# A change to a kernel

A Trainium2 kernel in raw Bass. Each change is traced through the code before it is run; then its result is given, and at the end why.

## The inputs

From the reference program:

~~~python
D_MODEL = 1024
BATCH = 1
SEQ = 1024
DEPTH = 1
DEC_BATCH = 8
DEC_SEQ = 16
PAST_LEN = 1024
CHUNK = 64
N_HEADS = 8
HEAD_DIM = 64
ATTN_W = N_HEADS * HEAD_DIM
N_IDX_HEADS = 8
IDX_DIM = 64
TOPK_MAX = 256
CONV_CH = 512
CONV_K = 31
FFN_HIDDEN = -(-8 * D_MODEL // (3 * 256)) * 256
NUM_BUCKETS = 32
MAX_DISTANCE = 128
Q_BLOCK = 128
EPS = 1e-6
NEG = -1e30
IN_SIZES = (ATTN_W, ATTN_W, ATTN_W, N_IDX_HEADS * IDX_DIM, IDX_DIM, N_IDX_HEADS, 2 * CONV_CH, D_MODEL, D_MODEL)
IN_COLS = 3 * ATTN_W + N_IDX_HEADS * IDX_DIM + IDX_DIM + N_IDX_HEADS + 2 * CONV_CH + 2 * D_MODEL
kernel_name = "hybrid_dsa_conformer_stream_step"
_drawn_inputs = setup_inputs
def setup_inputs(seed: int = 0) -> dict:
    key = jax.random.key(seed)
    ks = jax.random.split(key, 26)
    f32 = jnp.float32
    def nrm(k, shape, scale):
        return jax.random.normal(k, shape, f32) * scale
    def gain(k, shape):
        return 1.0 + 0.05 * jax.random.normal(k, shape, f32)
    return {
        "x_prompt": nrm(ks[0], (BATCH, SEQ, D_MODEL), 1.0),
        "x_sample": nrm(ks[1], (DEC_BATCH, DEC_SEQ, D_MODEL), 1.0),
        "cache_k": nrm(ks[2], (DEPTH, DEC_BATCH, PAST_LEN, N_HEADS, HEAD_DIM), 1.0),
        "cache_v": nrm(ks[3], (DEPTH, DEC_BATCH, PAST_LEN, N_HEADS, HEAD_DIM), 1.0),
        "cache_idx_k": nrm(ks[4], (DEPTH, DEC_BATCH, PAST_LEN, IDX_DIM), 1.0),
        "state_conv": nrm(ks[5], (DEPTH, DEC_BATCH, CONV_K - 1, CONV_CH), 0.5),
        "rel_bias": nrm(ks[6], (NUM_BUCKETS, N_HEADS), 0.5),
        "norm_mix_g": gain(ks[7], (DEPTH, D_MODEL)),
        "w_in": nrm(ks[8], (DEPTH, D_MODEL, IN_COLS), D_MODEL ** -0.5),
        "q_norm_g": gain(ks[9], (DEPTH, HEAD_DIM)),
        "k_norm_g": gain(ks[10], (DEPTH, HEAD_DIM)),
        "idx_k_norm_g": gain(ks[11], (DEPTH, IDX_DIM)),
        "conv_dw_w": nrm(ks[12], (DEPTH, CONV_K, 1, CONV_CH), CONV_K ** -0.5),
        "conv_dw_b": nrm(ks[13], (DEPTH, CONV_CH), 0.02),
        "conv_ln_g": gain(ks[14], (DEPTH, CONV_CH)),
        "conv_ln_b": nrm(ks[15], (DEPTH, CONV_CH), 0.02),
        "w_conv_out": nrm(ks[16], (DEPTH, CONV_CH, D_MODEL), CONV_CH ** -0.5),
        "w_attn_out": nrm(ks[17], (DEPTH, ATTN_W, D_MODEL), ATTN_W ** -0.5),
        "w_out": nrm(ks[18], (DEPTH, D_MODEL, D_MODEL), D_MODEL ** -0.5),
        "norm_ffn_g": gain(ks[19], (DEPTH, D_MODEL)),
        "w_ffn_gate": nrm(ks[20], (DEPTH, D_MODEL, FFN_HIDDEN), D_MODEL ** -0.5),
        "w_ffn_up": nrm(ks[21], (DEPTH, D_MODEL, FFN_HIDDEN), D_MODEL ** -0.5),
        "w_ffn_down": nrm(ks[22], (DEPTH, FFN_HIDDEN, D_MODEL), FFN_HIDDEN ** -0.5),
    }
def setup_inputs(seed=0):
    import zlib
    import numpy as np
    out = dict(_drawn_inputs(seed))
    spreads = {}
    factors = {'q_norm_g': 8.0, 'conv_dw_b': 4.082, 'conv_ln_g': 2.869, 'conv_ln_b': 7.909}
    for name, (base, spread) in spreads.items():
        noise = np.random.default_rng([zlib.crc32(name.encode()), seed]).standard_normal(out[name].shape)
        drawn = base * np.exp(spread * noise) if base else spread * noise
        out[name] = __import__('jax').numpy.asarray(drawn.astype(out[name].dtype))
    for name, factor in factors.items():
        out[name] = (out[name] * factor).astype(out[name].dtype)
    return out
~~~

## The kernel

This version passes the check below. Parts that the changes do not touch are left out, as marked.

~~~python
import math
from contextlib import ExitStack
import itertools
import numpy as np
import concourse.bass as bass
from concourse import mybir
F32 = mybir.dt.float32
F32R = mybir.dt.float32r
I32 = mybir.dt.int32
U16 = mybir.dt.uint16
U8 = mybir.dt.uint8
ALU = mybir.AluOpType
ACT = mybir.ActivationFunctionType
AX = mybir.AxisListType
P = 128
D = 1024
NP = 1024
NS, QS = 8, 16
PAST = 1024
NTOK = NP + NS * QS
NT = NTOK // P
PB = NP // P
G = 384
NG = NTOK // G
H, HD = 8, 64
HP = H // 2
AW = H * HD
CH = 512
CT = CH // P
CK = 31
HIST = CK - 1
# ... lines 32 to 39 left out
LS = PAST + NS * QS
# ... lines 41 to 44 left out
UP = HIST + NP
US = HIST + QS
NSEL = PB - 1
UW = UP + NS * US
SLAB = 53184
CONVO = 17088
# ... lines 51 to 65 left out
class Chain:
    def __init__(self, eng, sem):
        self.eng, self.sem, self.n, self.base, self.i, self.per = eng, sem, 0, 0, None, 0
    def add(self, ins):
        ins.then_inc(self.sem, 1)
        self.n += 1
    def loop(self, i, per):
        self.base, self.n, self.i, self.per = self.base + self.n, 0, i, per
# ... lines 74 to 76 left out
    def wait(self, but=0):
        at = self.base + self.n - but
        self.eng.wait_ge(self.sem, at if self.i is None else self.i * self.per + at)
    def link(self, ins):
        self.add(ins)
        self.wait()
def build(nc, A, O):
    with ExitStack() as ctx:
        sbuf0 = -(-nc.sbuf_base // 32) * 32
        ps = ctx.enter_context(nc.psum_tensor("ps", [P, 8 * 512], F32))
        def sem(name):
            return ctx.enter_context(nc.semaphore(name))
        at = [0]
        bufs = [0]
        def take(n, off=None):
            if off is None:
                off = at[0]
                at[0] += n
            return place(n, off, F32)
# ... lines 96 to 101 left out
        def bank(b, n=512, w=1):
            return ps[:, 512 * b:512 * (b + w - 1) + n]
# ... lines 104 to 113 left out
        delta = take(QS)
# ... lines 115 to 119 left out
        iwS = small[:, 64:72]
# ... lines 121 to 138 left out
        hT = take(KD * NTOK).rearrange("p (t k c) -> p t k c", t=NT, k=KD)
# ... lines 140 to 144 left out
        scoreS = take(LS)
        uT = take(CT * UW).rearrange("p (j t) -> p j t", j=CT)
        o_w = at[0]
        iqT = take(HP * NTOK, o_q).rearrange("p (c t) -> p c t", c=HP)
        wiq = take(KD * IDXC, o_k).rearrange("p (k c) -> p k c", k=KD)
        xb = take(3 * D, o_w).rearrange("p (s d) -> p s d", s=3)
        hb = take(3 * D, o_w + 3 * D).rearrange("p (s d) -> p s d", s=3)
        o = o_w + 6 * D
        ikcT = take(4 * PAST, o_w + 8 * PAST).rearrange("p (s t) -> p s t", s=4)
        o += 6 * PAST
        ikT = take(NTOK, o)
        o += NTOK
        rl = take(2 * LS, o_w + CONVO + NTOK).rearrange("p (s t) -> p s t", s=2)
# ... lines 158 to 174 stand in the diff
        o = o_gmix + 3 * LS // 4
        thr = place(NSEL, o, I32)
        flip = place(NSEL, o + 8, I32)
        cnt = take(NSEL, o + 16)
        rest = take(NSEL, o + 24)
# ... lines 180 to 182 left out
        assert NSEL <= 8 and o + 50 <= o_gmix + D
        signs = place(LS, o_gmix + LS // 2, U8)
        thrf = thr.bitcast(F32)
        hhi = take_r(KD * NTOK, o_w).rearrange("p (t k c) -> p t k c", t=NT, k=KD)
        hlo = take_r(KD * NTOK, o_h).rearrange("p (t k c) -> p t k c", t=NT, k=KD)
# ... lines 188 to 212 left out
        NLOG = (PB - 2) * H
# ... lines 214 to 329 left out
        def S(name):
            if name not in s:
                s[name] = sem(name)
            return s[name]
        block = ctx.enter_context(nc.Block())
        def tok(t, n=P):
            return bass.ds(t * n, n)
# ... lines 337 to 339 left out
        before = {10: 0, 13: 1, 16: 2, 19: 3, 22: 4, 25: 5, 27: 6, 29: 7}
# ... lines 341 to 364 left out
        def step(i, kind):
# ... lines 366 to 374 left out
        NSIGN = 2
        signed = list(enumerate(select))[NSEL - NSIGN:]
        def qkv_bank(q):
            f, t = divmod(q, NT)
# ... lines 379 to 385 left out
            return 7 * c + at + 1 if m == 0 else 14 * m + 2 * at + c + 1
        def activated(i, what, c):
            at = ("22", "11", "12", "21").index(what)
            return 4 * c + at + 1 if i == 0 else 8 * i + 2 * at + c + 1
        def multiplied(i, what, c):
# ... lines 391 to 396 stand in the diff
        @block.sync
        def _(sp):
            def const(dst, src):
                sp.dma_start(dst, src).then_inc(S("const_in"), 16)
            sp.dma_start(ident, A["ident"]).then_inc(S("first_in"), 16)
            sp.dma_start(gmix, A["norm_mix_g"].partition_broadcast(P)).then_inc(S("first_in"), 16)
            for j in range(3):
                sp.dma_start(xb[:, j], A["x"][tok(j), :]).then_inc(S(f"x_in{j}"), 16)
# ... lines 405 to 411 left out
            const(delta, A["delta"])
# ... lines 413 to 418 left out
                const(st[0:120, c], A["state"][120 * c:120 * c + 120, :])
            with sp.Fori(1, NG) as i:
                for j in range(3):
                    sp.wait_ge(S("h_made"), i * 3 + j - 2)
                    sp.dma_start(xb[:, j], A["x"][tok(i * 3 + j), :]).then_inc(S(f"x_in{j}"), 16)
# ... lines 424 to 431 stand in the diff
            sp.dma_start(A["iw_scr"], iwN[:, NT - 1]).then_inc(S("iw_out"), 16)
            sp.wait_ge(S("iw_out"), 16)
            for h in range(H):
                sp.dma_start(iwS[h * QS:(h + 1) * QS, :],
                             A["iw_scr"].rearrange("(s q) h -> h q s", q=QS)[h],
# ... lines 437 to 454 stand in the diff
            for m in range(4, 12):
                sp.wait_ge(S("col_done"), NG * (m - 3))
                col_in(m // 4, m % 4)
            so = O["conv_sample"].rearrange("(s t) c -> s t c", s=NS)
            sp.dma_start(so[:, 0:HIST - QS], A["state"].rearrange("(s t) c -> s t c", s=NS)[:, QS:HIST])\
                .then_inc(S("out_state"), 16)
            sp.wait_ge(S("uo_made"), 2)
            sp.dma_start(so[:, HIST - QS:HIST], uo).then_inc(S("out_state"), 16)
            sp.dma_start(O["conv_prompt"], ut[0:HIST]).then_inc(S("out_state"), 16)
            for t in range(12, NCOL):
                sp.wait_ge(S("col_done"), NG * (t - 3))
                col_in(t // 4, t % 4)
                if t == NCOL - 4:
                    sp.wait_ge(S("mask_made"), 1)
                    sp.dma_start(A["mask_scr"], scoreS).then_inc(S("mask_out"), 16)
            sp.wait_ge(S("col_done"), NG * NCOL)
# ... lines 471 to 490 left out
            for h in range(H):
                r = slice(h * QS, (h + 1) * QS)
                sp.dma_start(biasS[r, PAST - P:PAST], skewed(h)[0:QS, 0:P]).then_inc(S("near_in"), 16)
# ... lines 494 to 510 left out
            def mask_in(st_):
                if st_ >= 2:
                    sp.wait_ge(S("biased"), unit_s[st_ - 2] + 1)
                sp.dma_start(maskS[st_ % 2], A["mask_scr"][st_ * QS:(st_ + 1) * QS].unsqueeze(0)
                             .to_broadcast([H, QS, LS])).then_inc(S(f"maskS_in{st_ % 2}"), 16)
# ... lines 516 to 557 left out
            for t in range(2):
                sp.dma_start(xs[:, t], A["x"][tok(t), :]).then_inc(S(f"x_in{t}"), 16)
# ... lines 560 to 585 left out
            def down_in(n):
# ... lines 587 to 593 left out
                sp.dma_start(fraw[n % 4], f_scr[ct][:, tok(g, G)]).then_inc(S(f"tile_in{n % 4}"), 16)
# ... lines 595 to 606 left out
            def y_out(g):
                for tt in range(3):
                    sp.wait_ge(S("y_made"), g * 6 + tt * 2 + 2)
                    sp.dma_start(O["y"][tok(g * 3 + tt), :], ys[:, tt]).then_inc(S(f"y_out{tt}"), 16)
# ... lines 611 to 617 left out
            sp.wait_ge(S("ik_out"), 16)
# ... lines 619 to 623 left out
        def _(pe):
            mm = nc.tensor.matmul
# ... lines 626 to 630 left out
            def turn_h(i):
                for j in range(3):
                    pe.wait_ge(S("h_made"), i * 3 + j + 1)
                    if i:
                        pe.wait_ge(S("hT_made"), (i * 3 + j - 2) * 2)
                        pe.wait_ge(S("h_high"), x_high(i - 1, j))
# ... lines 637 to 640 left out
            def indexer(i):
                for p, c in enumerate(blocks):
                    if not (i == 0 and p < 2):
                        pe.wait_ge(S("iq_made"), i * NIB + p - 1)
                    if p == 0:
                        pe.wait_ge(S("h_split"), 3 * i + NIQ + 3 if i else 3 + 1)
                    dst = bank(6 + (i * NIB + p) % 2, G) if c < HP else bank(6 + (i * NIB + p) % 2, G)[0:72]
                    for k in range(KD):
                        if i == 0 and p == 1:
                            pe.wait_ge(S("h_split"), 3 + 1 + k + 1)
# ... lines 651 to 657 left out
                    if p == 1 and i + 1 == NG:
                        pe.wait_ge(S("iq_made"), i * NIB + 1)
                        pe.wait_ge(S("hT_made"), 2 * NT)
                        pe.wait_ge(S("h_high"), x_high(i, 2))
# ... lines 662 to 664 left out
                        l.then_inc(S("ik_turned"), 1)
            turn_h(0)
            pe.wait_ge(S("wiq_in"), 64)
            mm(bank(7, RN)[0:H], relb[0:NB], onehot[0:NB]).then_inc(S("bias_done"), 1)
# ... lines 669 to 672 left out
            for c in range(2):
                for j in range(CT):
                    l = nc.tensor.transpose(bank(c)[:, j * P:j * P + 120], st[0:120, c, j * P:(j + 1) * P],
                                            ident[0:120, 0:120])
            l.then_inc(S("state_turned"), 1)
            pe.wait_ge(S("iq_made"), NG * NIB)
            pe.wait_ge(S("ikn_made"), 2)
            for t in range(NT):
# ... lines 681 to 737 stand in the diff
            for j in range(CT):
                nc.tensor.transpose(bank(6)[:, j * P:(j + 1) * P], us[:, j], ident)
            for j in range(CT):
                l = nc.tensor.transpose(bank(7)[0:HIST, j * P:(j + 1) * P], uT[:, j, NP:NP + HIST], ident)
            l.then_inc(S("u_turned"), 1)
            for m in range(2, 4):
                columns(2, m)
            with pe.Fori(3, NCOL // 4) as i:
                for m in range(4):
                    columns(i, m)
            pe.wait_ge(S("col_evac"), NG * NCOL)
# ... lines 749 to 785 left out
            def layer_sums(k, c):
                if k == 0:
                    pe.wait_ge(S("conv_made"), CT)
                    if c:
                        pe.wait_ge(S("d_made"), CT * c)
                else:
# ... lines 792 to 794 left out
                    else:
                        pe.wait_ge(S("d_made"), CT * NG)
# ... lines 797 to 802 left out
            def logits(i, p):
                b, c = pairs[p]
                L = (b + 1) * P
# ... lines 806 to 839 left out
            def weighted(i, p):
# ... lines 841 to 844 left out
                if step(i - 2, "sample") is not None:
                    pe.wait_ge(S("pT_made"), unit_s[step(i - 2, "sample")] + 1)
# ... lines 847 to 985 left out
        def _(act):
# ... lines 987 to 993 left out
            def turned_h(i):
                for j in range(3):
                    act.wait_ge(S("h_turned"), i * 3 + j + 1)
                    for c in range(2):
                        ac(hT[:, i * 3 + j:i * 3 + j + 1, 4 * c:4 * c + 4],
                           bank(2 * j + c).rearrange("p (o k t) -> p o k t", o=1, k=4), ACT.Copy).then_inc(S("hT_made"), 1)
                    if i >= 2:
                        act.wait_ge(S("iq_done"), (i - 1) * (HP + 1))
                    ac(xhi[i % 2][:, j], bank(2 * j, w=2).rearrange("p (k t) -> p k t", k=KD), ACT.Copy)\
                        .then_inc(S("h_high"), 1)
            def weights_high():
                act.wait_ge(S("wiq_in"), 64)
                ac(wikwhi, wikw, ACT.Copy).then_inc(S("h_high"), 1)
                for k in range(KD):
                    ac(wiqhi[:, k], wiq[:, k], ACT.Copy).then_inc(S("h_high"), 1)
# ... lines 1009 to 1011 left out
            for i in range(NG):
                if i + 1 < NG:
                    x_squares(i + 1)
                for p, c in enumerate(blocks):
# ... lines 1016 to 1020 left out
                    l.then_inc(S("iq_made"), 1)
                    if p == 1 and i + 1 < NG:
                        turned_h(i + 1)
                    if p == 1 and i + 1 == NG:
                        act.wait_ge(S("ik_turned"), 1)
                        ac(ikwN[:, 0:5], bank(2, 360).rearrange("p (t c) -> p t c", c=72), ACT.Copy)\
                            .then_inc(S("ikwN_made"), 1)
                        ac(ikwN[:, 5:9], bank(3, 288).rearrange("p (t c) -> p t c", c=72), ACT.Copy)\
                            .then_inc(S("ikwN_made"), 1)
            act.wait_ge(S("state_turned"), 1)
            for c in range(2):
                ac(uT[:, :, UP:].rearrange("p j (s t) -> p j s t", s=NS)[:, :, 4 * c:4 * c + 4, 0:HIST],
                   bank(c).rearrange("p (j t) -> p j t", j=CT)[:, :, 0:120].rearrange("p j (s t) -> p j s t", s=4),
                   ACT.Copy).then_inc(S("state_made"), 1)
            act.wait_ge(S("ik_turned"), 2)
# ... lines 1036 to 1073 stand in the diff
                    ac(signs[:, 0:L], sc, ACT.Sign, scale=-1.0, bias=thrf[:, n:n + 1], accum_out=cnt[:, n:n + 1])\
                        .then_inc(S("signs_made"), 1)
            def columns(t, glu):
                i, m = divmod(t, 4)
                e = m % 2
                if glu and t >= 2:
# ... lines 1080 to 1088 stand in the diff
                        l = ac(gb[:, e, tok(c, G)], bank(3 * (1 - e) + c, G), ACT.Sigmoid)
                    l.then_inc(S("col_evac"), 1)
                if not glu:
                    act.wait_ge(S("col_evac"), (t + 1) * NG)
                    act.dma_start(A["gate_scr"][bass.ds(t - NGLU, 1)].rearrange("o p t -> p (o t)"), gb[:, e])\
                        .then_inc(S(f"rows_out{e}"), 16)
            def qkv_high(f):
                act.wait_ge(S(f"wqkv_in{f % 2}"), 16 * (f // 2 + 1))
                ac(wqhi[f], wraw_[f], ACT.Copy).then_inc(S("qkv_high"), 1)
            for t in range(NCOL):
                columns(t, t < NGLU)
                if t == NGLU + 1:
                    act.wait_ge(S("u_turned"), 1)
                    ac(uo, bank(6), ACT.Copy).then_inc(S("uo_made"), 1)
                    ac(ut[0:HIST], bank(7)[0:HIST], ACT.Copy).then_inc(S("uo_made"), 1)
# ... lines 1104 to 1127 left out
            def turned(q):
                f, t = divmod(q, NT)
                act.wait_ge(S("qk_turned"), q + 1)
                if f < 2:
                    act.dma_start(O["k"][tok(t), HW * f:HW * f + HW], qn[:, q % 3]).then_inc(S(f"k_out{q % 3}"), 16)
                dst = (kT if f < 2 else qT)[:, 2 * (f % 2):2 * (f % 2) + 2, tok(t)]
                src = bank(4 + q % 3, HW).rearrange("p (c t) -> p c t", c=2)
                if f < 2:
                    ac(dst, src, ACT.Copy).then_inc(S("turn_made"), 1)
                else:
                    ac(dst, src, ACT.Copy, scale=qg).then_inc(S("turn_made"), 1)
            def values(t):
                act.wait_ge(S("qkv_done"), 5 * NT + t + 1)
                ac(vN[:, t, 0:HW], qkv_bank(4 * NT + t), ACT.Copy).then_inc(S("vN_low"), 1)
                ac(vN[:, t, HW:AW], qkv_bank(5 * NT + t), ACT.Copy).then_inc(S("vN_made"), 1)
                act.wait_ge(S("vN_low"), t + 1)
                act.wait_ge(S("vN_made"), t + 1)
                act.dma_start(O["v"][tok(t), :], vN[:, t]).then_inc(S(f"v_out{t % 3}"), 16)
            act.wait_ge(S("mask_made"), NSEL)
# ... lines 1147 to 1160 left out
            def layer_norm(k, c):
                if k == 0:
                    act.wait_ge(S("d_made"), CT * (c + 1))
                    if c >= 2:
                        act.wait_ge(S("sqsum_done"), c - 1)
                    ac(sqc[:, c % 2], cT[:, :, tok(c, G)], ACT.Square).then_inc(S("sq_made"), 1)
                else:
                    act.wait_ge(S("mask_out"), 16)
                    act.wait_ge(S("sqsum_done"), c + 1)
                    ac(std[:, tok(c, G)], bank(6, G), ACT.Copy).then_inc(S("std_made"), 1)
# ... lines 1171 to 1306 left out
            def first_product(m, c):
# ... lines 1308 to 1313 left out
                ac(p1t[c] if m % 2 else hidden_block(0, c, 0), bank(4 * c, TH), ACT.Copy).then_inc(S("p1_made"), 1)
# ... lines 1315 to 1351 left out
            for n in range(NG * FT):
# ... lines 1353 to 1359 left out
                ac(fhi[n % 4], fraw[n % 4], ACT.Copy).then_inc(S("w_high"), 1)
                ac(wdhi[n % 4], wdraw[n % 4], ACT.Copy).then_inc(S("w_high"), 1)
        @block.vector
        def _(dve):
            ve = nc.vector
            def low(lo, x, hi):
                return ve.tensor_tensor(lo, x, hi.bitcast(F32), ALU.subtract)
# ... lines 1367 to 1375 left out
            def x_low(i):
                for j in range(3):
                    dve.wait_ge(S("h_high"), x_high(i, j))
                    low(xlo[i % 2][:, j], hT[:, i * 3 + j], xhi[i % 2][:, j]).then_inc(S("h_split"), 1)
# ... lines 1380 to 1383 left out
            ve.tensor_scalar(brow[0:H], bank(7, RN)[0:H], bfar[0:H], None, ALU.subtract).then_inc(S("brow_made"), 1)
            dve.wait_ge(S("h_high"), 3 + 1)
            low(wikwlo, wikw, wikwhi).then_inc(S("h_split"), 1)
            for k in range(KD):
                dve.wait_ge(S("h_high"), 3 + 1 + k + 1)
                low(wiqlo[:, k], wiq[:, k], wiqhi[:, k]).then_inc(S("h_split"), 1)
# ... lines 1390 to 1393 left out
            ve.tensor_scalar(iwN, ikwN[:, :, HD:72], ISC, None, ALU.mult).then_inc(S("iw_made"), 1)
            ch.link(ve.tensor_tensor(ikn[:, :, 0:HD], ikwN[:, :, 0:HD], ikwN[:, :, 0:HD], ALU.mult))
            ve.tensor_reduce(ssq[:, 0:NT], ikn[:, :, 0:HD], AX.X, ALU.add).then_inc(S("ssik_made"), 1)
            dve.wait_ge(S("rik_made"), 1)
            ch.link(ve.tensor_tensor(ikwN[:, :, 0:HD], ikwN[:, :, 0:HD],
                                     rsq[:, 0:NT].unsqueeze(2).to_broadcast([P, NT, HD]), ALU.mult))
            for c in range(2):
                ve.tensor_tensor(ikn[:, :, 64 * c:64 * c + 64], ikwN[:, :, 0:HD],
                                 ikg.unsqueeze(1).to_broadcast([P, NT, HD]), ALU.mult).then_inc(S("ikn_made"), 1)
            dve.wait_ge(S("iq_done"), NG * NIB)
            ch.add(ve.memset(uT[:, :, 0:HIST], 0.0))
            n = 0
            dve.wait_ge(S("iw_made"), 1)
            for b in range(2, PB):
                L = (b + 1) * P
                if b == 4:
# ... lines 1410 to 1416 stand in the diff
                    w = iwN[:, b, h:h + 1]
                    if h == 0:
                        l = ve.tensor_scalar(score[b], rl[:, n % 2, 0:L], w, None, ALU.mult)
                    else:
                        dve.wait_ge(S("term_added"), n)
# ... lines 1422 to 1430 stand in the diff
                        ch.wait(1)
                    ch.add(ve.tensor_scalar(hits[j % 2][:, 0:L], sc, thrf[:, n:n + 1], None, op, ALU.add,
                                            accum_out=cnt[:, n:n + 1]))
                ch.wait()
            tiles = list(enumerate(select))
# ... lines 1436 to 1442 stand in the diff
                count(ALU.is_ge, tiles[own])
                value = -1.0 if bit == 31 else float(1 << bit)
                ch.add(ve.tensor_scalar(flip[:, own], cnt[:, own], float(TOPK), value, ALU.is_lt, ALU.mult))
                dve.wait_ge(S("signs_made"), NSIGN * (32 - bit))
                ch.link(ve.tensor_tensor(diff, cnt[:, other], kvec, ALU.subtract))
                ch.link(ve.tensor_scalar(flip[:, other], diff, 0.0, value, ALU.is_gt, ALU.mult))
# ... lines 1449 to 1455 left out
            dve.wait_ge(S("u_made"), 2 * CT)
# ... lines 1457 to 1467 left out
            for i, n in enumerate([NSEL - 1] + list(range(NSEL - 1))):
                sc, L = select[n]
# ... lines 1470 to 1476 left out
                ve.scalar_tensor_tensor(sc, hit[:, 0:L], NEG, sc, ALU.mult, ALU.add).then_inc(S("mask_made"), 1)
            dve.wait_ge(S("u_turned"), 1)
            dve.wait_ge(S("u_made"), 2 * CT)
            dve.wait_ge(S("mask_out"), 16)
            def conv_tap(j, d):
# ... lines 1482 to 1488 left out
                ch.wait()
# ... lines 1490 to 1493 left out
            def qkv_low(f):
                dve.wait_ge(S("qkv_high"), f + 1)
                low(wqlo[f], wraw_[f], wqhi[f]).then_inc(S("qkv_split"), 1)
# ... lines 1497 to 1510 left out
            def less_mean(c):
                dve.wait_ge(S("csum_done"), c + 1)
                for j in range(CT):
                    ve.scalar_tensor_tensor(cT[:, j, tok(c, G)], bank(6, G), -1.0 / CH, cT[:, j, tok(c, G)],
                                            ALU.mult, ALU.add).then_inc(S("d_made"), 1)
            def over_std(j):
# ... lines 1517 to 1519 left out
                else:
                    ve.tensor_tensor(cT[:, j - NG], cT[:, j - NG], std, ALU.mult).then_inc(S("dn_made"), 1)
            def normalize(unit):
# ... lines 1523 to 1526 left out
                ve.tensor_scalar(p, p, rc[:, e:e + 1], None, ALU.mult).then_inc(S("p_made"), 1)
            def bias_max(dst, src, add, e, start):
                return ve.tensor_tensor_reduce(dst, src, add, -1.0, start, ALU.add, ALU.min, nmx[:, e:e + 1])
            def diagonal(st_):
# ... lines 1531 to 1535 left out
                for par in range(2):
                    r = slice(64 * par, 64 * par + 64)
                    t = slice(NP + st_ * QS, NP + (st_ + 1) * QS)
                    ve.tensor_copy(q[r, :, QS * par:QS * par + QS], qT[r, :, t]).then_inc(S("qbd_made"), 1)
            def biased(unit):
                kind, n, u = unit
                dve.wait_ge(S("qk_done"), u + 1)
                if kind == "sample":
                    if n:
                        dve.wait_ge(S("p_turned"), unit_s[n - 1] + 1)
                    else:
                        dve.wait_ge(S("dn_made"), CT)
# ... lines 1548 to 1551 left out
                e, L = n % 4, (b + 1) * P
# ... lines 1553 to 1826 left out
            for n in range(NG * FT):
                dve.wait_ge(S("w_high"), NPROD * NMAT + 2 * n + 1)
                low(flo[n % 4], fraw[n % 4], fhi[n % 4]).then_inc(S("w_split"), 1)
                dve.wait_ge(S("w_high"), NPROD * NMAT + 2 * n + 2)
                low(wdlo[n % 4], wdraw[n % 4], wdhi[n % 4]).then_inc(S("w_split"), 1)
# ... lines 1832 to 1835 left out
        def _(pool):
            gp = nc.gpsimd
# ... lines 1838 to 1843 left out
            ch.wait()
            def norm_group(i):
                for j in range(3):
                    pool.wait_ge(S("ss_made"), i * 3 + j + 1)
                    ch.link(gp.tensor_tensor(ms[:, j:j + 1], ss[:, j:j + 1], per_d, ALU.mult))
                    ch.link(gp.tensor_tensor(ms[:, j:j + 1], ms[:, j:j + 1], epsc, ALU.add))
                    gp.tensor_tensor(rstd[:, j:j + 1], ms[:, j:j + 1], mhalf[:, 0:1], ALU.pow)\
# ... lines 1851 to 1853 left out
                ch.loop(i - 1, 6)
                norm_group(i)
            ch.done(NG - 1)
            pool.wait_ge(S("const_in"), 16 * NCONST)
            ch.link(gp.tensor_scalar(qg, qg, HD ** -0.5, 0.0, ALU.mult, ALU.add))
# ... lines 1859 to 1877 stand in the diff
                if t < NGLU and t % 2:
                    j = t // 2
                    pool.wait_ge(S("col_evac"), NG * (t + 1))
                    a, b = (v.rearrange("p c t -> p (c t)") for v in (acopy, sigb))
                    gp.tensor_tensor(uT[:, j, HIST:UP], a[:, 0:NP], b[:, 0:NP], ALU.mult).then_inc(S("u_made"), 1)
                    gp.tensor_tensor(uSamp[:, j, :, HIST:US], a[:, NP:NTOK].rearrange("p (s q) -> p s q", s=NS),
                                     b[:, NP:NTOK].rearrange("p (s q) -> p s q", s=NS), ALU.mult)\
                        .then_inc(S("u_made"), 1)
                if t == NGLU - 1:
                    pool.wait_ge(S("u_made"), 2 * CT)
                    for j in range(CT):
                        l = gp.tensor_copy(us[:, j].rearrange("p (s q) -> p s q", s=NS), uSamp[:, j, :, HIST:US])
                    l.then_inc(S("us_made"), 1)
            def inverse_norm(q):
# ... lines 1892 to 1896 left out
                gp.tensor_tensor(rsq[:, r], msq[:, r], mhalf[:, 0:4], ALU.pow).then_inc(S("rsq_made"), 1)
            def gain(q):
# ... lines 1899 to 1903 left out
                gp.tensor_tensor(qn[:, q % 3], raw[:, q % 3], kg[:, HW * f:HW * f + HW],
                                 ALU.mult).then_inc(S("qn_made"), 1)
# ... lines 1906 to 1911 left out
            pool.wait_ge(S("near_in"), 16 * 3 * H)
            for i in range(len(steps)):
                if step(i, "prompt") is not None:
                    for n in (2 * step(i, "prompt"), 2 * step(i, "prompt") + 1):
# ... lines 1916 to 1918 left out
                        if b < 2:
                            ch.link(gp.tensor_copy(nb[n % 2], near[:, h]))
                            gp.memset(nb[n % 2][0:CHUNK, 2 * P - CHUNK:2 * P], NEG).then_inc(S("nb_made"), 1)
# ... lines 1922 to 1925 left out
                if step(i + 2, "sample") is not None:
                    st_ = step(i + 2, "sample")
                    pool.wait_ge(S(f"maskS_in{st_ % 2}"), 16 * (st_ // 2 + 1))
                    gp.tensor_tensor(maskS[st_ % 2], maskS[st_ % 2], biasS, ALU.add).then_inc(S("maskS_made"), 1)
# ... lines 1930 to 1940 left out
            def hidden_product(i, c, which):
# ... lines 1942 to 1947 left out
                gp.tensor_tensor(b, b, x, ALU.mult).then_inc(S("fp_made"), 1)
# ... lines 1949 to 1952 left out
def layouts(i):
# ... lines 1954 to 1961 left out
    out = {
        "x": cat(i["x_prompt"][0], i["x_sample"].reshape(-1, D)),
        "ident": np.eye(P, dtype=np.float32),
        "delta": con(np.tile(np.eye(QS, dtype=np.float32), (H, 1))),
# ... lines 1966 to 2000 left out
    A = {k[3:]: nc.dram_tensor(k, v.shape, mybir.dt.from_np(v.dtype), kind="ExternalInput").ap()
         for k, v in arrays.items()}
# ... lines 2003 to 2012 left out
~~~

## The check

Each version is built for the chip and then run in the instruction-level simulator with its race detector on. The run must end, and the outputs must be finite and agree with the reference within bounds. A version can fail by a data race, a semaphore race, a deadlock, NaN or inf, wrong values, a read of memory that it has not written, or a refusal by the build. The simulator fills memory that was never written with NaN and refuses most reads of bytes that still belong to an earlier tile.

## Change 1, to the kernel above

~~~diff
--- before.py
+++ after.py
@@ -158,17 +158,20 @@
         ikwN = take(NT * 72, o_w + 3 * LS).rearrange("p (t c) -> p t c", t=NT)
         ikn = take(NT * P, o_w + 3 * LS + NT * 72).rearrange("p (t c) -> p t c", t=NT)
         assert 3 * LS + NT * 72 + NT * P <= 6 * D
-        iqS = take(H * P, o).rearrange("p (s h q) -> p s h q", s=NS, h=H)
+        iqS = take(H * P // 2, o).rearrange("p (r h q) -> p r h q", r=NS // 2, h=H)
         o += H * P
         o_wikw = o
         wikw = take(KD * 72, o).rearrange("p (k c) -> p k c", k=KD)
         o += KD * 72
-        SW = take(NS * P, o).rearrange("p (s t) -> p s t", s=NS)
+        SW = take(NS * 2 * QS, o).rearrange("p (s t) -> p s t", s=NS)
         o += NS * P
+        o_st = o
         st = take(2 * CH, o).rearrange("p (s c) -> p s c", s=2)
         o += 2 * CH
         ikwT = take(NTOK, o)
+        rlN = take(NS * P, o).rearrange("p (s t) -> p s t", s=NS)
         o += NTOK
+        rlS = [uT[:, j, HIST:UP] for j in range(CT)] + [take(PAST, o_w + PAST * j) for j in range(3)] + [take(PAST, o_st)]
         hits = [place(LS, o_gmix + LS // 4 * e, U8) for e in range(2)]
         hit = hits[0]
         upto = place(LS, o_gmix + LS // 4, U16)
@@ -391,6 +394,23 @@
             return 8 * i + 2 * ("22", "11", "12", "21").index(what) + c + 1
         NTERM = {1: 0, 5: 1, 6: 2, 4: 3, 7: 4, 2: 0, 3: 0}
         WTERM = {1: 0, 5: 1, 6: 2, 7: 3, 3: 4, 2: 0, 4: 0}
+        sampled = {2: 0, 4: 1, 6: 2, 7: 3, 9: 4, 10: 5, 12: 6, 13: 7, 15: 8}
+        NSU = NS + 1
+        CORDER = (1, 2, 0)
+        def score_bank(b, p, e):
+            L, o = (b + 1) * P, 1536 * (p % 2)
+            if b >= 6:
+                o = 1024 * (2 * (p % 2) + e)
+            elif e == 0:
+                o += 1024 if L <= 512 else 1536 - L
+            return ps[:, o:o + L]
+        def score_pieces(b):
+            L = (b + 1) * P
+            if L <= 512:
+                return [(0, 0, L), (1, 0, L)]
+            if b < 6:
+                return [(0, 0, L - 512), (1, 0, 512), (0, L - 512, L), (1, 512, L)]
+            return [(0, 0, 512), (1, 0, 512), (0, 512, L), (1, 512, L)]
         def x_high(i, j):
             return j + 1 if i == 0 else 3 * i + NIQ + j + 1
         NXH = 3 * NG + NIQ
@@ -424,8 +444,9 @@
             sp.wait_ge(S("brow_made"), 1)
             sp.dma_start(A["bias_scr"], brow[0:H].unsqueeze(1).to_broadcast([H, P, RN])).then_inc(S("bias_out"), 16)
             sp.wait_ge(S("iq_done"), 2 * (HP + 1))
-            for st_ in range(4):
-                sp.dma_start(ikcT[0:HD, st_], A["cache_ik"][st_]).then_inc(S(f"ikc_in{st_}"), 16)
+            for st_ in range(NS):
+                e, r = divmod(st_, NS // 2)
+                sp.dma_start(ikcT[64 * e:64 * e + 64, r], A["cache_ik"][st_]).then_inc(S("ikc_in"), 16)
             sp.wait_ge(S("ikn_made"), 2)
             sp.dma_start(O["ik"].rearrange("(t p) d -> p t d", p=P), ikn[:, :, 0:HD]).then_inc(S("ik_out"), 16)
             sp.wait_ge(S("iw_made"), 1)
@@ -437,18 +458,17 @@
                              allow_slow_non_contiguous=True).then_inc(S("iws_in"), 16)
             sp.wait_ge(S("iq_made"), NG * (HP + 1))
             for h in range(H):
-                sp.dma_start(iqS[0:HD, :, h], iqT[64 * (h % 2):64 * (h % 2) + 64, h // 2, NP:NTOK]
-                             .rearrange("p (s q) -> p s q", s=NS)).then_inc(S("iqs_in"), 16)
+                for e in range(2):
+                    sp.dma_start(iqS[64 * e:64 * e + 64, :, h],
+                                 iqT[64 * (h % 2):64 * (h % 2) + 64, h // 2, NP + 64 * e:NP + 64 * e + 64]
+                                 .rearrange("p (r q) -> p r q", q=QS)).then_inc(S("iqs_in"), 16)
             sp.wait_ge(S("iq_done"), NG * (HP + 1))
             def col_in(i, m):
                 sp.dma_start(wcol[:, m], A["w_cols"][bass.ds(i * 4 + m, 1)].rearrange("o p k c -> p (o k) c"))\
                     .then_inc(S(f"tile_in{m}"), 16)
             for m in range(4):
                 col_in(0, m)
-            for st_ in range(4, NS):
-                sp.wait_ge(S("logit_done"), NLOG + st_ - 3)
-                sp.dma_start(ikcT[0:HD, st_ - 4], A["cache_ik"][st_]).then_inc(S(f"ikc_in{st_ - 4}"), 16)
-            sp.wait_ge(S("heads_summed"), NS)
+            sp.wait_ge(S("heads_summed"), 1)
             def qkv_in(f):
                 sp.dma_start(wraw_[f], A["w_qkv"][f // 2][:, :, HW * (f % 2):HW * (f % 2) + HW]).then_inc(S(f"wqkv_in{f % 2}"), 16)
             qkv_in(0)
@@ -681,57 +701,68 @@
                 l = nc.tensor.transpose(bank(2, w=3)[:, t * P:(t + 1) * P], ikn[:, t], ident)
             l.then_inc(S("ik_turned"), 1)
             pe.wait_ge(S("ikT_made"), 3)
-            n = 0
-            for b in range(2, PB):
+            def sample_logits(u):
+                if u == 0:
+                    pe.wait_ge(S("iqs_in"), 16 * 2 * H)
+                    pe.wait_ge(S("ikc_in"), 16 * NS)
+                else:
+                    pe.wait_ge(S("sample_relu"), 2 * u)
+                if u < NS:
+                    r, k0 = u // 2, 512 * (u % 2)
+                    for e in range(2):
+                        h = slice(64 * e, 64 * e + 64)
+                        mm(bank(6 + e), iqS[h, r], ikcT[h, r, k0:k0 + 512]).then_inc(S("sample_done"), 1)
+                else:
+                    for r in range(NS // 2):
+                        for e in range(2):
+                            h = slice(64 * e, 64 * e + 64)
+                            l = mm(bank(6 + e)[:, r * P:(r + 1) * P], iqS[h, r], ikT[h, NP:NTOK])
+                            if r == NS // 2 - 1:
+                                l.then_inc(S("sample_done"), 1)
+            for p in range(NLOG // 2):
+                b, c = 2 + p // HP, p % HP
                 L = (b + 1) * P
-                for c in range(HP):
-                    if n >= 4:
-                        pe.wait_ge(S("relu_done"), n - 2)
-                    for o0 in range(0, L, 512):
-                        w = min(512, L - o0)
-                        for e in range(2):
-                            r = slice(64 * e, 64 * e + 64)
-                            l = mm(bank(2 * ((n + e) % 4), w=2)[:, o0:o0 + w], iqT[r, c, tok(b)], ikT[r, o0:o0 + w])
-                            if o0 + w == L:
-                                l.then_inc(S("logit_done"), 1)
-                    n += 2
-            pe.wait_ge(S("relu_done"), n)
-            pe.wait_ge(S("iqs_in"), 16 * H)
+                if p == 4 * HP:
+                    pe.wait_ge(S("relu_done"), 2 * p)
+                    pe.wait_ge(S("sample_relu"), 2 * NSU)
+                elif p >= 2:
+                    pe.wait_ge(S("relu_done"), 2 * p - 2)
+                for e, o0, o1 in score_pieces(b):
+                    r = slice(64 * e, 64 * e + 64)
+                    l = mm(score_bank(b, p, e)[:, o0:o1], iqT[r, c, tok(b)], ikT[r, o0:o1])
+                    if o1 == L:
+                        l.then_inc(S("logit_done"), 1)
+                if p in sampled:
+                    sample_logits(sampled[p])
+            pe.wait_ge(S("relu_done"), NLOG - 2)
+            pe.wait_ge(S("sample_relu"), 2 * NSU)
             pe.wait_ge(S("sw_made"), NS)
-            def sum_heads(st_):
-                pe.wait_ge(S("relu_done"), n + st_ + 1)
-                for o0, w in ((0, 512), (512, 512), (1024, 128)):
-                    l = mm(bank(5, w=3)[:, o0:o0 + w], SW[:, st_], rl[:, st_ % 2, o0:o0 + w],
-                           start=st_ == 0, stop=st_ == NS - 1)
-                l.then_inc(S("heads_summed"), 1)
-            for st_ in range(NS):
-                pe.wait_ge(S(f"ikc_in{st_ % 4}"), 16 * (st_ // 4 + 1))
-                if st_:
-                    pe.wait_ge(S("relu_done"), n + st_)
-                q = iqS[0:HD, st_]
-                for o0 in (0, 512):
-                    mm(bank(2, w=3)[:, o0:o0 + 512], q, ikcT[0:HD, st_ % 4, o0:o0 + 512])
-                mm(bank(4, P), q, ikT[0:HD, NP:NTOK]).then_inc(S("logit_done"), 1)
-                if st_:
-                    sum_heads(st_ - 1)
-            sum_heads(NS - 1)
-            pe.wait_ge(S("scoreS_copied"), 1)
+            for o0, w in ((0, 512), (512, 512), (PAST, P)):
+                for r in range(2):
+                    for g in range(NS // 2):
+                        st_ = 2 * g + r
+                        terms = rlS[st_][:, o0:o0 + w] if o0 < PAST else rlN[:, st_]
+                        l = mm(bank(0, w=3)[32 * g:32 * g + 32, o0:o0 + w], SW[:, st_], terms, start=r == 0, stop=r == 1)
+            l.then_inc(S("heads_summed"), 1)
             pe.wait_ge(S("state_made"), 2)
+            pe.wait_ge(S("relu_done"), NLOG)
             def columns(i, m, first=False):
                 t = i * 4 + m
                 pe.wait_ge(S("col_split"), t + 1)
-                for c in range(NG):
-                    if first and m < 2:
-                        pe.wait_ge(S("h_split"), NXH + c + 1)
+                for j, c in enumerate(CORDER):
+                    if first and m == 0:
+                        pe.wait_ge(S("h_split"), NXH + j + 1)
+                    elif first and m == 1:
+                        pe.wait_ge(S("scoreS_copied"), 1)
                     else:
-                        pe.wait_ge(S("col_evac"), (t - 2) * NG + c + 1)
+                        pe.wait_ge(S("col_evac"), (t - 2) * NG + j + 1)
                     for k in range(KD):
                         l = mm3(bank(3 * (1 - m % 2) + c, G).rearrange("p (t c) -> p t c", c=P),
                                 wcolhi[:, m, k], wcollo[:, m, k],
                                 hhi[:, 3 * c:3 * c + 3, k], hlo[:, 3 * c:3 * c + 3, k], k == 0, k == KD - 1)
                     l.then_inc(S("col_done"), 1)
             for t in range(NGLU):
-                columns(t // 4, t % 4, t < 4)
+                columns(t // 4, t % 4, t < 2)
             for m in range(2):
                 columns(2, m)
             pe.wait_ge(S("us_made"), 1)
@@ -1036,38 +1067,39 @@
             for c in range(3):
                 w = min(512, NTOK - 512 * c)
                 ac(ikT[:, 512 * c:512 * c + w], bank(2 + c, w), ACT.Copy).then_inc(S("ikT_made"), 1)
-            n = 0
+            def sample_relu(u, e):
+                act.wait_ge(S("sample_done"), 2 * u + e + 1)
+                if u < NS:
+                    l = ac(rlS[4 * e + u // 2][:, 512 * (u % 2):512 * (u % 2) + 512], bank(6 + e), ACT.Relu)
+                else:
+                    l = ac(rlN[:, 4 * e:4 * e + 4], bank(6 + e).rearrange("p (r t) -> p r t", r=4), ACT.Relu)
+                l.then_inc(S("sample_relu"), 1)
             act.wait_ge(S("bias_out"), 16)
-            for b in range(2, PB):
-                for h in range(H):
-                    act.wait_ge(S("logit_done"), n + 1)
-                    if n >= 2:
-                        act.wait_ge(S("term_added"), n - 1)
-                    ac(rl[:, n % 2, 0:(b + 1) * P], bank(2 * (n % 4), w=2)[:, 0:(b + 1) * P], ACT.Relu)\
-                        .then_inc(S("relu_done"), 1)
-                    n += 1
+            for n in range(NLOG):
+                p, e = divmod(n, 2)
+                b = 2 + p // HP
+                act.wait_ge(S("logit_done"), 2 * p + 2 if b in (4, 5) else n + 1)
+                if n >= 2:
+                    act.wait_ge(S("term_added"), n - 1)
+                ac(rl[:, n % 2, 0:(b + 1) * P], score_bank(b, p, e), ACT.Relu).then_inc(S("relu_done"), 1)
+                if p - 1 in sampled:
+                    sample_relu(sampled[p - 1], e)
             def col_high(i, m):
                 act.wait_ge(S(f"tile_in{m}"), i * 16 + 16)
                 ac(wcolhi[:, m], wcol[:, m], ACT.Copy).then_inc(S("col_high"), 1)
-            act.wait_ge(S("term_added"), n)
-            act.wait_ge(S("iqs_in"), 16 * H)
+            act.wait_ge(S("iqs_in"), 16 * 2 * H)
             for m in range(3):
                 col_high(0, m)
-            for st_ in range(NS):
-                act.wait_ge(S("logit_done"), n + st_ + 1)
-                if st_ >= 2:
-                    act.wait_ge(S("heads_summed"), st_ - 1)
-                ac(rl[:, st_ % 2], bank(2, w=3, n=128), ACT.Relu).then_inc(S("relu_done"), 1)
-                c = st_ - (NS - NG)
-                if c >= 0:
-                    ac(hhi[:, 3 * c:3 * c + 3], hT[:, 3 * c:3 * c + 3], ACT.Copy).then_inc(S("h_high"), 1)
-            act.wait_ge(S("heads_summed"), NS)
-            ac(scoreS, bank(5, w=3, n=P), ACT.Copy).then_inc(S("scoreS_copied"), 1)
+            act.wait_ge(S("heads_summed"), 1)
+            ac(scoreS, bank(0, w=3, n=P), ACT.Copy).then_inc(S("scoreS_copied"), 1)
+            ac(hhi[:, 0:3], hT[:, 0:3], ACT.Copy).then_inc(S("h_high"), 1)
             def sign_step(g):
                 step = g - g // 6
                 if g % 6 == 5 or step >= 32:
                     return
                 act.wait_ge(S("thr_made"), step + 1)
+                if step == 0:
+                    act.wait_ge(S("score_done"), NSEL)
                 for j, (n, (sc, L)) in enumerate(signed):
                     if step or j:
                         act.wait_ge(S("signs_made"), NSIGN * step + j)
@@ -1080,9 +1112,9 @@
                     act.wait_ge(S("u_made"), 2 * (t // 2))
                 if not glu and t >= NGLU + 2:
                     act.wait_ge(S(f"rows_out{e}"), (i * 2 + m // 2 - NGLU // 2) * 16)
-                for c in range(NG):
-                    sign_step(t * NG + c)
-                    act.wait_ge(S("col_done"), t * NG + c + 1)
+                for j, c in enumerate(CORDER):
+                    sign_step(t * NG + j)
+                    act.wait_ge(S("col_done"), t * NG + j + 1)
                     if glu:
                         l = ac((acopy if e else sigb)[:, c], bank(3 * (1 - e) + c, G), ACT.Copy if e else ACT.Sigmoid)
                     else:
@@ -1410,7 +1442,7 @@
                     dve.wait_ge(S("iws_in"), 16 * H)
                     ch.wait()
                     for st_ in range(NS):
-                        ve.tensor_scalar(SW[:, st_, st_ * QS:(st_ + 1) * QS], delta, iwS[:, st_:st_ + 1], None, ALU.mult)\
+                        ve.tensor_scalar(SW[:, st_, QS * (st_ % 2):QS * (st_ % 2) + QS], delta, iwS[:, st_:st_ + 1], None, ALU.mult)\
                             .then_inc(S("sw_made"), 1)
                 for h in range(H):
                     dve.wait_ge(S("relu_done"), n + 1)
@@ -1422,9 +1454,6 @@
                         l = ve.scalar_tensor_tensor(score[b], rl[:, n % 2, 0:L], w, score[b], ALU.mult, ALU.add)
                     l.then_inc(S("term_added"), 1)
                     n += 1
-            for c in range(NG):
-                dve.wait_ge(S("h_high"), NXH + c + 1)
-                low(hlo[:, 3 * c:3 * c + 3], hT[:, 3 * c:3 * c + 3], hhi[:, 3 * c:3 * c + 3]).then_inc(S("h_split"), 1)
             def count(op, tiles):
                 for j, (n, (sc, L)) in enumerate(tiles):
                     if j >= 2:
@@ -1436,7 +1465,7 @@
             own, other = slice(0, NSEL - NSIGN), slice(NSEL - NSIGN, NSEL)
             for j, (n, (sc, L)) in enumerate(signed):
                 ch.add(ve.memset(kvec[:, j:j + 1], float(L - 2 * TOPK)))
-            dve.wait_ge(S("score_done"), NSEL)
+            dve.wait_ge(S("score_done"), NSEL - NSIGN)
             ve.memset(thr, 0).then_inc(S("thr_made"), 1)
             dve.wait_ge(S("thr_made"), 1)
             for bit in range(31, -1, -1):
@@ -1859,19 +1888,35 @@
             pool.wait_ge(S("ssik_made"), 1)
             ch.link(gp.tensor_scalar(msq[:, 0:NT], ssq[:, 0:NT], 1.0 / HD, EPS, ALU.mult, ALU.add))
             gp.tensor_tensor(rsq[:, 0:NT], msq[:, 0:NT], mhalf[:, 0:NT], ALU.pow).then_inc(S("rik_made"), 1)
+            def low(lo, x, hi):
+                return gp.tensor_tensor(lo, x, hi.bitcast(F32), ALU.subtract)
+            pool.wait_ge(S("ik_out"), 16)
+            pool.wait_ge(S("ik_turned"), 2)
+            for c in CORDER[:2]:
+                if c == 2:
+                    pool.wait_ge(S("sample_done"), 4)
+                for t in range(3 * c, 3 * c + 3):
+                    ch.add(gp.tensor_copy(hhi[:, t], hT[:, t]))
+                for t in range(3 * c, 3 * c + 3):
+                    ch.wait(2 if t == 3 * c else 0)
+                    l = low(hlo[:, t], hT[:, t], hhi[:, t])
+                    if t < 3 * c + 2:
+                        ch.add(l)
+                l.then_inc(S("h_split"), 1)
             for b in range(2, PB):
                 L = (b + 1) * P
                 pool.wait_ge(S("term_added"), H * (b - 1))
                 gp.memset(score[b][0:CHUNK, L - CHUNK:L], NEG).then_inc(S("score_done"), 1)
-            def low(lo, x, hi):
-                return gp.tensor_tensor(lo, x, hi.bitcast(F32), ALU.subtract)
             def col_low(t):
                 pool.wait_ge(S("col_high"), t + 1)
                 low(wcollo[:, t % 4], wcol[:, t % 4], wcolhi[:, t % 4]).then_inc(S("col_split"), 1)
-            for m in range(3):
-                col_low(m)
+            col_low(0)
             pool.wait_ge(S("scoreS_copied"), 1)
             gp.tensor_tensor(scoreS[:, PAST:LS], scoreS[:, PAST:LS], newneg, ALU.add).then_inc(S("score_done"), 1)
+            pool.wait_ge(S("h_high"), NXH + 1)
+            low(hlo[:, 0:3], hT[:, 0:3], hhi[:, 0:3]).then_inc(S("h_split"), 1)
+            for m in range(1, 3):
+                col_low(m)
             pool.wait_ge(S("state_made"), 2)
             for t in range(NCOL - 3):
                 col_low(t + 3)
~~~

### Trace

1. The hunks, in diff order.
- Buffers: `iqS` halves to [P, 4, 8, 16] over 128 partitions; `SW` shrinks to [P, 8, 32]; `o_st`, `rlN` and `rlS` (four in `uT`, three at `o_w`, one over `st`) are new.
- Helpers: `sampled`, `NSU = 9`, `CORDER`, `score_bank`, `score_pieces`.
- sync: eight `ikc_in` DMAs, sixteen `iqs_in` DMAs, `heads_summed` waited at 1.
- tensor: prompt logits go through `score_bank`; sample units use banks 6 and 7 with `sample_done`/`sample_relu`; the head sum goes to banks 0-2 in 32-row pieces; columns follow `CORDER`.
- scalar: relu loop with `sample_relu` inside; `hhi[:, 0:3]` copied last.
- vector: `SW` written at `QS * (st_ % 2)`; `hlo` work removed; `score_done` waited at 5.
- gpsimd: `hhi`/`hlo` for groups 1 and 2, then group 0; `col_low` reordered.

2. Sample indices. The cache load gives `e, r = divmod(st_, 4)`, so sample 5 sits at partitions 64-127, slot 1. The `iqS` DMA takes columns `NP + 64 * e` onward, split (r q), so its slot r is also sample 4e + r. ACT writes `rlS[4 * e + u // 2]`, with PE using `r = u // 2`: u=0 gives samples 0 and 4, keys 0-511; u=7 gives 3 and 7, keys 512-1023. u=8 fills `rlN[:, 4 * e:4 * e + 4]`. `ikn` is duplicated in both 64-column halves, so `ikT[h, NP:NTOK]` is valid for the upper half. The indices agree.

3. Loads before use. `iqs_in` gets 8 x 2 x 16 = 256, and PE waits `16 * 2 * H` = 256. `ikc_in` gets 8 x 16 = 128, and PE waits `16 * NS` = 128. Only the full sum is awaited, so sharing one semaphore is sound under the Trainium skill's DMA page (a DMA's 16 increments arrive independently). The printed waits in front of those DMAs (`h_made`, `brow_made`, `iq_done`, `ikn_made`, `iw_made`, `iw_out`, `iq_made`) concern work before the logits, so no circle is visible there.

4. PSUM layout of the prompt scores. At b=2, L=384: e=1 takes bank 0 and e=0 bank 2 of a trio. At b=4, L=640: e=0 takes columns 896-1535 and e=1 takes 0-639, so bank 1 holds parts of both. Can two row tiles write bank 1 at once? The pieces are e0 to bank 1 (128 columns), e1 to bank 0 (512), e0 to bank 2, e1 to bank 1. The second bank-1 write follows a 512-column matmul on its own rows, which started after the 128-column one. The Trainium skill's TensorE page says matmuls start and end in program order, so the first bank-1 write has finished streaming. Nothing accumulates there, so cleared bits do not matter. ACT reads only after `2 * p + 2 if b in (4, 5)`, so it does not meet e1's write. At b=5 the split is 256 columns and has the same shape.

5. Reuse of a trio. At p=2, PE waits `relu_done` 2, the pair p=0. At p=10 it waits 18, the pairs 0 to 8. Trios alternate, so this closes. Sample units own banks 6 and 7, and unit u waits `sample_relu` at 2u. That closes for u up to 8 provided ACT performs the earlier units.

6. ACT against PE by hand. `HP` = 4, `NLOG` = 48, so p runs 0 to 23 and b=6 begins at p=16. `logit_done` rises by exactly two per p: the partial pieces end at 128, 256 or 512, which differ from L when L exceeds 512.
First unit: PE issues p=2, then unit 0. ACT's code is `if p - 1 in sampled`, so unit 0 is taken in p=3, after each relu of that pair. PE issues p=3 after waiting `relu_done` 4 only, so ACT proceeds.
Middle: unit 4 is issued after p=9 and drained in ACT's p=10. PE at p=10 waits `relu_done` 18 and then issues the pair; unit 5 afterwards waits `sample_relu` 10, which ACT supplies in p=10, whose logits are already out. This is fine.
Consecutive keys 12, 13: unit 7 after p=13 waits 14, supplied in ACT's p=13. Fine.

7. Last unit, the boundary. Unit 8 is issued after p=15. ACT would drain it in p=16, n=32 and 33. Who supplies the final count before PE goes on? PE at p=16 executes
`if p == 4 * HP:` `pe.wait_ge(S("relu_done"), 2 * p)` and `pe.wait_ge(S("sample_relu"), 2 * NSU)`.
It needs `relu_done` 32 and `sample_relu` 18 before any matmul of p=16. Up to then `logit_done` is 16 x 2 = 32.
ACT finishes n=31, giving `relu_done` 32. Its `sample_relu` count is 16: unit 7 was drained in p=14, and 14 is not a key, so p=15 drains nothing. At n=32 it executes `act.wait_ge(S("logit_done"), 2 * p + 2 if b in (4, 5) else n + 1)` with b=6, so it wants 33. `sample_relu(8, 0)` stands after that relu.
PE waits for 18 with 16 present; ACT waits for 33 with 32 present. Each missing increment lies behind the other's wait.

8. Could another increment break the circle? `logit_done` is raised in the printed change only in this PE loop, and the older raises in the sample block are removed. `sample_relu` is a new name, raised only inside ACT's `def sample_relu`. DVE needs `relu_done` 33 next and supplies only `term_added`; gpsimd is past `sample_done` 4, long met, and needs `term_added` 40 next. Neither raises a missing count. The circle holds on every schedule.

9. Memory before that point. gpsimd writes `hhi[:, 3:6]` (o_w + 3072 to 6144) over `ikwN` and `ikn` after `ik_out` 16 and `ik_turned` 2. `hhi[:, 8]` covers o_w + 8192 to 9216, which is `ikcT` slot 0; `sample_done` 4 ends units 0 and 1, its only readers. `rlS[4..6]` end at o_w + 3072, below these. `rlS[7]` overlays `st`, written after ACT's `state_turned` wait. The `hlo` overlay rests on left-out lines and is not judged. The copies and subtracts are ordered by `ch.wait(2)` for the first tile and `ch.wait()` after.

10. Later parts. Head sum: sample 2g + r lands on rows 32g + 16r, with the other half of `SW` presumed cleared in left-out lines. Columns: m=0 uses banks 3-5 after `relu_done` 48, m=1 uses banks 0-2 after `scoreS_copied`; PE and ACT share `CORDER`. `score_done` 5 suits five own tiles, and ACT waits 7 before signing. These are never reached.

11. Weighing. The bank-1 sharing and the overlays close where the lines are printed. The circle between PE's `sample_relu` wait at p=16 and ACT's `logit_done` wait at n=32 is certain and comes before the head sum. The forecast is that the run stops with PE and ACT waiting on each other.

Verdict before the run: it deadlocks (chance of passing: 3 in 100).

### Result

The version failed with a data race.

~~~text
PsumBankConflict: PSUM bank conflict (core 0): PE WRITE(ps) and the earlier PE WRITE(ps) both use PSUM bank 1, partitions 0-31, and nothing orders them: the earlier instruction is PE instruction #484 and engine PE is only synchronized with PE instructions through #481. PSUM collision: two Tensor Engine matmuls from different row tiles (stationary operands at SBUF partitions 0 and 64, tiling mode 64x128) write the same PSUM bank quadrant (partitions 0-127 and 0-127) without ordering. The PE array runs different row tiles of one tiling mode concurrently; on trn2 this is NRT error 1004 (PSUM_COLLISION) at 4 or more fp32 columns per matmul and silently wrong sums at 1-2 columns.
Prior Instruction I-1739 :  PE Matmult wait:S[relu_done]>=14 out=[dt.float32@ps_set+896:[[4096, 128], [1, 128]]] in=[dt.float32@buf27_75_set:[[1152, 64], [1, 128]], dt.float32@buf22_70_set+512:[[4608, 64], [1, 128]]] start_tensor_calc=True stop_tensor_calc=True tile_size=(64, 128) tile_position=(0, 0) 
Current Instruction I-1742 :  PE Matmult out=[dt.float32@ps_set+512:[[4096, 128], [1, 128]]] in=[dt.float32@buf27_75_set+74240:[[1152, 64], [1, 128]], dt.float32@buf22_70_set+295424:[[4608, 64], [1, 128]]] start_tensor_calc=True stop_tensor_calc=True tile_size=(64, 128) tile_position=(64, 0)  update:S[logit_done]++1
~~~

## Trying a fix

At p=8 (b=4, `relu_done` 14) the earlier matmul, row position 0, writes `ps` columns 896-1023; the current one, row position 64, writes 512-639. Both lie in bank 1, brought in by `score_bank` and `score_pieces`. Queue order does not separate row tiles, so step 4's argument fails. The same holds for all p from 8 to 15, in banks 1 and 4; b=5 shares 256 columns each. The second write needs the first one's completion. A PE semaphore between them keeps the three-bank layout that leaves banks 6 and 7 free. The circle of step 7 is hidden behind this: p=16 writes only banks 0-3, so its `sample_relu` wait is early. p=17 first writes banks 6 and 7, and the wait belongs there.

~~~diff
--- before.py
+++ after.py
@@ -725,10 +725,15 @@
                 if p == 4 * HP:
                     pe.wait_ge(S("relu_done"), 2 * p)
-                    pe.wait_ge(S("sample_relu"), 2 * NSU)
                 elif p >= 2:
                     pe.wait_ge(S("relu_done"), 2 * p - 2)
+                if p == 4 * HP + 1:
+                    pe.wait_ge(S("sample_relu"), 2 * NSU)
                 for e, o0, o1 in score_pieces(b):
+                    if b in (4, 5) and e == 1 and o1 == L:
+                        pe.wait_ge(S("shared_bank"), p - 2 * HP + 1)
                     r = slice(64 * e, 64 * e + 64)
                     l = mm(score_bank(b, p, e)[:, o0:o1], iqT[r, c, tok(b)], ikT[r, o0:o1])
+                    if b in (4, 5) and e == 0 and o0 == 0:
+                        l.then_inc(S("shared_bank"), 1)
                     if o1 == L:
                         l.then_inc(S("logit_done"), 1)
~~~

The new count rises once for each p from 8 to 15, and each wait asks for exactly the increments already issued, so it adds no circle. At p=16 PE can raise `logit_done` 33 and 34; ACT then drains unit 8 and supplies `sample_relu` 18 for p=17. One more semaphore is taken, likely within the limit. The main risk is a later fault in the early `hhi` and `hlo` writes or the uncleared `SW` halves, which rest on left-out lines. Chance of passing: 77 in 100.

The patched version passed the check.

The run passed, so it bears out the semaphore between the two row tiles and the wait moved to p=17; neither of the two edits was tested alone, and the patched version was not run on a chip. The patch cures the fault: the second write of a shared bank now waits for the first one's completion. "p=17 first writes banks 6 and 7" holds for prompt pairs only: sample units write them from p=2. The forecast's "uncleared `SW` halves" was a guess at left-out lines.

## Why change 1 failed

The deciding rule is in the Trainium skill's PSUM page: different row tiles may not access one bank at the same time, and software must synchronize them. Before the change, `bank(2 * ((n + e) % 4), w=2)` gave each e whole banks of its own.

The second fault has its own rule: a wait must not stand in front of the work that lets the other engine supply the awaited count. ACT drains unit 8 only after p=16's logits, so PE may ask for that drain only after it has issued those logits; the patch asks at p=17.

Harm on a chip is unclear. The TensorE page reports matmuls starting and ending in program order, and e=1's 512-column matmul on its own rows separates the two writes, so they likely do not overlap. The PSUM page still demands synchronization.

The trace in hindsight. Step 4 found the shared bank and then closed it with "so the first bank-1 write has finished streaming". It took measured matmul order as synchronization, without applying the PSUM page's sentence that leaves different row tiles to software. No wait stands between `(0, 0, L - 512)` and `(1, 512, L)`, and that showed the refusal before the run. Step 11's "The bank-1 sharing and the overlays close" repeats the error.

Steps 6 to 8 recount correctly, but their deadlock was not reached, because the conflict comes eight pairs earlier, at p=8. The trace forecast the later of the two faults. The patched version mends both, so its pass does not show the deadlock separately; that rests on the count in step 7.

To carry over. When a change packs the outputs of matmuls from different row tiles of one tiling mode closely in PSUM, work out the bank of every piece, and give the row tiles separate banks or order their writes of one bank and quadrant by a wait or an explicit drain. Between such writes, queue order or an intervening matmul does not satisfy the check.
